# A change to a kernel

A Trainium2 kernel in Tile for eight cores. Each change is traced through the code before it is run; then its result is given, and at the end why.

## The inputs

From the reference program:

~~~python
D_MODEL = 2048
BATCH = 1
SEQ = 512
DEPTH = 1
N_META = 16
GRID_W = 64
Q_BLOCK = 128
HEAD_DIM = 128
MIX_WIDTH = D_MODEL
A_WIDTH = MIX_WIDTH // 2
A_HEADS = A_WIDTH // HEAD_DIM
A_KV_HEADS = 2
A_GROUP = A_HEADS // A_KV_HEADS
B_WIDTH = MIX_WIDTH - A_WIDTH
B_V_DIM = HEAD_DIM
B_QK_DIM = HEAD_DIM // 2
B_HEADS = B_WIDTH // B_V_DIM
ROPE_THETA = 10000.0
NORM_EPS = 1e-6
A_Q_COLS = A_HEADS * HEAD_DIM
A_KV_COLS = A_KV_HEADS * HEAD_DIM
A_GATE_COLS = A_WIDTH
B_QK_COLS = B_HEADS * 2 * B_QK_DIM
B_V_COLS = B_HEADS * B_V_DIM
B_GATE_COLS = B_WIDTH
IN_PROJ_SIZES = (A_Q_COLS, A_KV_COLS, A_KV_COLS, A_GATE_COLS,
                 B_QK_COLS, B_QK_COLS, B_V_COLS, B_GATE_COLS)
IN_PROJ_WIDTH = sum(IN_PROJ_SIZES)
SPLIT_POINTS = tuple(int(c) for c in np.cumsum(IN_PROJ_SIZES)[:-1])
kernel_name = "hybrid_gqa_axial_diffattn_alibi_sandwich"
_drawn_inputs = setup_float32
def setup_float32(seed: int = 0) -> dict:
    key = jax.random.key(0)
    ks = jax.random.split(key, 13)
    f32 = jnp.float32
    return {
        "x": jax.random.normal(ks[0], (BATCH, SEQ, D_MODEL), f32),
        "meta_tokens": jax.random.normal(ks[1], (N_META, D_MODEL), f32),
        "pre_norm_g": 1.0 + 0.02 * jax.random.normal(ks[2], (DEPTH, D_MODEL), f32),
        "w_in": jax.random.normal(ks[3], (DEPTH, D_MODEL, IN_PROJ_WIDTH), f32) * D_MODEL ** -0.5,
        "q_norm_g": 1.0 + 0.02 * jax.random.normal(ks[4], (DEPTH, HEAD_DIM), f32),
        "k_norm_g": 1.0 + 0.02 * jax.random.normal(ks[5], (DEPTH, HEAD_DIM), f32),
        "lambda_q1": 0.1 * jax.random.normal(ks[6], (DEPTH, B_QK_DIM), f32),
        "lambda_k1": 0.1 * jax.random.normal(ks[7], (DEPTH, B_QK_DIM), f32),
        "lambda_q2": 0.1 * jax.random.normal(ks[8], (DEPTH, B_QK_DIM), f32),
        "lambda_k2": 0.1 * jax.random.normal(ks[9], (DEPTH, B_QK_DIM), f32),
        "subln_g": 1.0 + 0.02 * jax.random.normal(ks[10], (DEPTH, B_V_DIM), f32),
        "w_out": jax.random.normal(ks[11], (DEPTH, MIX_WIDTH, D_MODEL), f32) * MIX_WIDTH ** -0.5,
        "post_norm_g": 1.0 + 0.02 * jax.random.normal(ks[12], (DEPTH, D_MODEL), f32),
    }
def setup_float32(seed=0):
    import zlib
    import numpy as np
    out = dict(_drawn_inputs(seed))
    spreads = {}
    factors = {'q_norm_g': 25.986,
     'k_norm_g': 21.807,
     'lambda_q1': 3.014,
     'lambda_k2': 8.0,
     'subln_g': 9.347,
     'post_norm_g': 35.769}
    for name, (base, spread) in spreads.items():
        noise = np.random.default_rng([zlib.crc32(name.encode()), seed]).standard_normal(out[name].shape)
        drawn = base * np.exp(spread * noise) if base else spread * noise
        out[name] = __import__('jax').numpy.asarray(drawn.astype(out[name].dtype))
    for name, factor in factors.items():
        out[name] = (out[name] * factor).astype(out[name].dtype)
    return out
def setup_inputs():
    return {k: jnp.asarray(v).astype(jnp.bfloat16) for k, v in setup_float32(0).items()}
~~~

## The kernel

This version passes the check below.

~~~python
import math
import numpy as np
import concourse.bass as bass
import concourse.tile as tile
from concourse import mybir
from concourse.masks import make_identity
BF = mybir.dt.bfloat16
F32 = mybir.dt.float32
ACT = mybir.ActivationFunctionType
ALU = mybir.AluOpType
AX = mybir.AxisListType
G = [list(range(8))]
EPS = 1e-6
D = 2048
KT = 16
NB = 4
QA, KA, VA, GA, QB, KB, VB, GB = 0, 1024, 1280, 1536, 2560, 3584, 4608, 5632
def input_shard_spec():
    eight = ("core_a", "core_b", "hbm")
    return {"w_out": (None, None, eight), "post_norm_g": (None, eight), "meta_tokens": (eight, None)}
def rope_tables():
    inv = 10000.0 ** (-np.arange(0, 64, 2, dtype=np.float32) / 64.0)
    t = np.arange(512)
    row = (t // 64).astype(np.float32)[:, None] * inv[None]
    col = (t % 64).astype(np.float32)[:, None] * inv[None]
    ang = np.concatenate([row, col], 1)
    both = np.stack([np.cos(ang), np.sin(ang)], 0).astype(np.float32)
    return both.reshape(2, 4, 128, 64).transpose(2, 0, 1, 3).copy()
def kernel(tc, ins, outs):
    nc = tc.nc
    E = mybir.EngineType
    SYNC = mybir.DependencyInfo(mybir.DependencyClass.Sync, mybir.DependencyReason.DATA)
    def after(a, b):
        tc.add_manual_dep(a.ins, b.ins.name, SYNC, reason="order")
    x = ins["x"][0]
    w = ins["w_in"][0].rearrange("(t p) c -> p t c", p=128)
    w_out = ins["w_out"][0].rearrange("(t p) c -> p t c", p=128)
    out = outs[0][0]
    rope_d = nc.inline_tensor(rope_tables(), name="rope_tab")
    slope_d = nc.inline_tensor(
        (-(2.0 ** -(np.arange(8, dtype=np.float32) + 1.0))).reshape(8, 1).astype(np.float32), name="slope_tab"
    )
    with (
        tc.sbuf_pool(name="c", bufs=1) as cp,
        tc.sbuf_pool(name="wk", bufs=2) as wp,
        tc.tile_pool(name="tp", bufs=2, space=bass.MemoryType.PSUM) as tpp,
        tc.tile_pool(name="mm", bufs=3, space=bass.MemoryType.PSUM) as mmp,
        tc.tile_pool(name="sp", bufs=1, space=bass.MemoryType.PSUM) as spp,
    ):
        hs = [cp.tile([128, 4, 64], BF, name=f"hs{c}") for c in range(4)]
        hms = cp.tile([128, KT, 2], BF, name="hms")
        hmr = cp.tile([128, 8, KT, 2], BF, name="hmr")
        hc = [cp.tile([128, 4, 512], BF, name=f"hc{c}") for c in range(4)]
        kvm = cp.tile([128, 5, 64], BF, name="kvm")
        kvall = cp.tile([128, 8, 5, 64], BF, name="kvall")
        obs = [cp.tile([128, 2, 128], BF, name=f"obs{b}") for b in range(2)]
        obr = [cp.tile([128, 8, 2, 128], BF, name=f"obr{b}") for b in range(2)]
        oas = [cp.tile([128, 128], BF, name=f"oas{b}") for b in range(NB)]
        oar = [cp.tile([128, 8, 128], BF, name=f"oar{b}") for b in range(NB)]
        sss = [cp.tile([128, 1], F32, name=f"sss{b}") for b in range(NB)]
        ssr = [cp.tile([128, 8, 1], F32, name=f"ssr{b}") for b in range(NB)]
        fs = [cp.tile([128, 256], BF, name=f"fs{b}") for b in range(NB)]
        fr = [cp.tile([128, 8, 256], BF, name=f"fr{b}") for b in range(NB)]
        shared = hc + [hmr, kvall] + obr + oar + ssr + fr
        with (
            tc.manual_schedule(),
            tc.collective(replica_groups=G, shared_outs=[t[:] for t in shared], sems=len(shared) + 1) as cc,
        ):
            kernel_body(nc, tc, cc, ins, after, x, w, w_out, out, rope_d, slope_d, cp, wp, tpp, mmp, spp,
                        hs, hms, hc, hmr, kvm, kvall, obs, obr, oas, oar, sss, ssr, fs, fr)
def kernel_body(nc, tc, cc, ins, after, x, w, w_out, out, rope_d, slope_d, cp, wp, tpp, mmp, spp,
                hs, hms, hc, hmr, kvm, kvall, obs, obr, oas, oar, sss, ssr, fs, fr):
    sem_i = [0]
    local = cc.sems[-1]
    ninc = nc.gpsimd.remote_dma_broadcast_local_sem_inc
    def bcast(dst, src, pat):
        sem = cc.sems[sem_i[0]]
        sem_i[0] += 1
        inc = cc.remote_dma_broadcast_einops(dst, src, remote_sem=sem, repeat=pat)
        cc.wait_inc(sem, inc, acquire=[dst])
    nc.scalar.preload_act_table_set("natural_log_exp_and_others")
    xs = cp.tile([66, D], BF, name="xs")
    pid = nc.sync.partition_id()
    nc.sync.dma_start(out=xs[0:64, :], in_=x[bass.ds(pid * 64, 64), :])
    nc.scalar.dma_start(out=xs[64:66, :], in_=ins["meta_tokens"][:, :])
    g16 = cp.tile([128, 128], BF, name="g16")
    nc.vector.memset(g16[:], 0.0)
    nc.scalar.dma_start(out=g16[0:16, :], in_=ins["pre_norm_g"][0].rearrange("(t p) -> t p", p=128))
    dpid = nc.vector.partition_id()
    apid = nc.scalar.partition_id()
    wkv = cp.tile([128, KT, 192], BF, name="wkv")
    wq = {n: cp.tile([128, KT, 128], BF, name=f"w{n}") for n in ("kb", "qb", "qa", "gb", "ga")}
    wo = cp.tile([128, KT, 256], BF, name="wo")
    xcol = cp.tile([128, 4, 256], BF, name="xcol")
    kvoff = KA + (pid // 4) * 128 + ((pid // 2) % 2) * 256 + (pid % 2) * 64
    for h in range(2):
        k = slice(8 * h, 8 * h + 8)
        nc.sync.dma_start(out=wkv[:, k, 64:192], in_=w[:, k, bass.ds(VB + pid * 128, 128)])
        nc.sync.dma_start(out=wkv[:, k, 0:64], in_=w[:, k, bass.ds(kvoff, 64)])
    ident = cp.tile([128, 128], BF, name="ident")
    ones = cp.tile([128, 128], BF, name="ones")
    make_identity(nc, ident[:])
    gain = cp.tile([128, 2, 128], BF, name="gain")
    rope = cp.tile([128, 2, 4, 64], F32, name="rope")
    lamv = cp.tile([128, 4, 64], BF, name="lamv")
    subc = cp.tile([128, 1], BF, name="subc")
    slope = cp.tile([128, 1], F32, name="slope")
    pg = cp.tile([128, 256], BF, name="pg")
    mT = cp.tile([128, KT, 128], BF, name="mT")
    nc.gpsimd.memset(mT[:], 0.0)
    nc.gpsimd.memset(ones[:], 1.0)
    epsc = cp.tile([128, 1], F32, name="epsc")
    nc.vector.memset(epsc[:], EPS)
    def rsqrt(dst, src, n):
        t = wp.tile([src.shape[0], src.shape[1]], F32, name="rs_t")
        nc.scalar.activation(t[:], src, ACT.Ln, bias=epsc[0 : src.shape[0], 0:1], scale=1.0 / n)
        nc.scalar.activation(dst, t[:], ACT.Exp, scale=-0.5)
    gT = cp.tile([128, KT], BF, name="gT")
    pt = tpp.tile([128, 128], BF, name="pt")
    nc.tensor.transpose(pt[:], g16[:], ident[:])
    nc.vector.tensor_copy(gT[:], pt[:, 0:KT])
    ssx = cp.tile([66, 2], F32, name="ssx")
    rx = cp.tile([66, 2], F32, name="rx")
    xq = cp.tile([66, 2, 1024], BF, name="xq")
    nc.scalar.activation(xq[:, 0, :], xs[:, 0:1024], ACT.Square, accum_out=ssx[:, 0:1])
    nc.vector.tensor_tensor_reduce(out=xq[:, 1, :], in0=xs[:, 1024:2048], in1=xs[:, 1024:2048], scale=1.0 / D, scalar=EPS, op0=ALU.mult, op1=ALU.add, accum_out=ssx[:, 1:2])
    nc.scalar.activation(rx[:, 0:1], ssx[:, 0:1], ACT.Ln, bias=ssx[:, 1:2], scale=1.0 / D)
    nc.scalar.activation(rx[:, 1:2], rx[:, 0:1], ACT.Exp, scale=-0.5)
    dh = cp.tile([66, 66], BF, name="dh")
    dl = cp.tile([66, 66], BF, name="dl")
    nc.vector.tensor_scalar(out=dh[:], in0=ident[0:66, 0:66], scalar1=rx[:, 1:2], scalar2=None, op0=ALU.mult)
    nc.vector.scalar_tensor_tensor(out=dl[:], in0=ident[0:66, 0:66], scalar=rx[:, 1:2], in1=dh[:], op0=ALU.mult, op1=ALU.subtract)
    ev = None
    for c in range(4):
        pt = tpp.tile([128, 4, 66], F32, name="pt") if c < 2 else mmp.tile([128, 4, 66], F32, name="mm")
        for i in range(4):
            kt = 4 * c + i
            nc.tensor.matmul(pt[:, i, :], lhsT=xs[:, 128 * kt : 128 * kt + 128], rhs=dh[:], start=True, stop=False)
            nc.tensor.matmul(pt[:, i, :], lhsT=xs[:, 128 * kt : 128 * kt + 128], rhs=dl[:], start=False, stop=True)
        ev = nc.vector.tensor_tensor(out=hs[c][:], in0=pt[:, :, 0:64], in1=gT[:, 4 * c : 4 * c + 4].unsqueeze(2).broadcast_to([128, 4, 64]), op=ALU.mult)
        nc.vector.tensor_tensor(out=hms[:, 4 * c : 4 * c + 4, :], in0=pt[:, :, 64:66], in1=gT[:, 4 * c : 4 * c + 4].unsqueeze(2).broadcast_to([128, 4, 2]), op=ALU.mult)
        sem = cc.sems[sem_i[0]]
        sem_i[0] += 1
        inc = 0
        for i in range(4):
            inc += cc.remote_dma_broadcast_einops(hc[c][:, i, :].rearrange("p (r f) -> p r f", r=8), hs[c][:, i, :], remote_sem=sem, repeat="R p f -> S p R f", local_sem=local)
        cc.wait_inc(sem, inc, acquire=[hc[c][:]])
    bcast(hmr[:], hms[:], "R p k f -> S p R k f")
    ld = []
    def load(o, i):
        d = nc.sync.dma_start(out=o, in_=i)
        if len(ld) < 3:
            after(d, ev)
        else:
            after(d, ld[-3])
        ld.append(d)
    load(slope[:], slope_d[bass.ds(pid, 1), 0].partition_broadcast(128))
    load(rope[:], rope_d[:, :, :, :])
    for n, o in (("kb", KB), ("qb", QB), ("gb", GB), ("qa", QA), ("ga", GA)):
        for h in range(2):
            k = slice(8 * h, 8 * h + 8)
            load(wq[n][:, k, :], w[:, k, bass.ds(o + pid * 128, 128)])
        if n == "gb":
            nc.sync.dma_start(out=subc[:], in_=ins["subln_g"][0].rearrange("(p f) -> p f", f=1))
            nc.sync.dma_start(out=pg[:], in_=ins["post_norm_g"][0].partition_broadcast(128))
    for h in range(2):
        load(wo[:, 8 * h : 8 * h + 8, :], w_out[:, 8 * h : 8 * h + 8, :])
    load(xcol[:], x[:, bass.ds(pid * 256, 256)].rearrange("(j p) c -> p j c", p=128))
    nc.gpsimd.dma_start(out=gain[:, 0, :], in_=ins["q_norm_g"][0].partition_broadcast(128))
    nc.gpsimd.dma_start(out=gain[:, 1, :], in_=ins["k_norm_g"][0].partition_broadcast(128))
    for i, n in enumerate(("lambda_q1", "lambda_k1", "lambda_q2", "lambda_k2")):
        nc.gpsimd.dma_start(out=lamv[:, i, :], in_=ins[n][0].partition_broadcast(128))
    dist = cp.tile([128, 912], F32, name="dist")
    biasT = cp.tile([128, 912], F32, name="biasT")
    nc.gpsimd.iota(dist[:], pattern=[[-1, 912]], base=400, channel_multiplier=1, allow_small_or_imprecise_dtypes=True)
    qz = [cp.tile([128, 512], BF, name=f"qz{i}") for i in range(2)]
    nc.gpsimd.memset(qz[0][64:128, :], 0.0)
    nc.gpsimd.memset(qz[1][0:64, :], 0.0)
    nc.gpsimd.tensor_scalar(out=dist[:], in0=dist[:], scalar1=slope[:, 0:1], scalar2=0.0, op0=ALU.mult, op1=ALU.add)
    cg = cp.tile([128, 2, 4, 128], F32, name="cg")
    sg = cp.tile([128, 2, 4, 128], F32, name="sg")
    gq = cp.tile([128, 2, 128], F32, name="gq")
    gn = cp.tile([128, 2, 128], F32, name="gn")
    sc = (1.0 / math.sqrt(128.0), 1.0)
    for i in range(2):
        nc.gpsimd.tensor_scalar(out=gq[:, i, :], in0=gain[:, i, :], scalar1=sc[i], scalar2=0.0, op0=ALU.mult, op1=ALU.add)
        nc.gpsimd.tensor_scalar(out=gn[:, i, :], in0=gain[:, i, :], scalar1=-sc[i], scalar2=0.0, op0=ALU.mult, op1=ALU.add)
        for a in range(2):
            for b in range(2):
                o = slice(64 * a + 32 * b, 64 * a + 32 * b + 32)
                p = slice(64 * a + 32 * (1 - b), 64 * a + 32 * (1 - b) + 32)
                t = slice(32 * a, 32 * a + 32)
                nc.gpsimd.tensor_tensor(out=cg[:, i, :, o], in0=rope[:, 0, :, t], in1=gq[:, i, o].unsqueeze(1).broadcast_to([128, 4, 32]), op=ALU.mult)
                g_ = gn if b == 0 else gq
                nc.gpsimd.tensor_tensor(out=sg[:, i, :, o], in0=rope[:, 1, :, t], in1=g_[:, i, p].unsqueeze(1).broadcast_to([128, 4, 32]), op=ALU.mult)
    vB = cp.tile([128, 5, 128], BF, name="vB")
    kv = spp.tile([128, 3, 512], F32, name="s")
    kvo = [kv[:, j // 2, 192 * (j % 2) : 192 * (j % 2) + 192] for j in range(5)]
    for c in range(4):
        for j in range(4):
            for i in range(4):
                kt = 4 * c + i
                nc.tensor.matmul(kvo[j], lhsT=hc[c][:, i, 128 * j : 128 * j + 128], rhs=wkv[:, kt, :], start=kt == 0 and j % 2 == 0, stop=kt == KT - 1, skip_group_check=True)
    nc.vector.tensor_copy(mT[:, :, 0:16].rearrange("p k (r t) -> p r k t", r=8), hmr[:])
    for kt in range(KT):
        nc.tensor.matmul(kvo[4], lhsT=mT[:, kt, :], rhs=wkv[:, kt, :], start=kt == 0, stop=kt == KT - 1, skip_group_check=True)
    for j in range(5):
        nc.scalar.activation(kvm[:, j, :], kvo[j][:, 0:64], ACT.Copy)
    bcast(kvall[:], kvm[:], "R p j f -> S p R j f")
    cc.wait_inc(local, 16 * ninc, acquire_for_writing=[t[:] for t in hs], block_collective=True)
    for j in range(5):
        nc.vector.tensor_copy(vB[:, j, :], kvo[j][:, 64:192])
    kT = cp.tile([128, 528], BF, name="kT")
    def chpass(n, meta=False, ps=None, half=None):
        if ps is None:
            ps = mmp.tile([128, 512], F32, name="mm")
        pm = mmp.tile([128, 16], F32, name="mm") if meta else None
        for kt in range(KT) if half is None else range(8 * half, 8 * half + 8):
            nc.tensor.matmul(ps[:], lhsT=wq[n][:, kt, :], rhs=hc[kt // 4][:, kt % 4, :], start=kt == 0, stop=kt == KT - 1)
        if meta:
            for kt in range(KT):
                nc.tensor.matmul(pm[:], lhsT=wq[n][:, kt, :], rhs=mT[:, kt, 0:16], start=kt == 0, stop=kt == KT - 1)
        return ps, pm
    ps, pm = chpass("kb", True)
    nc.vector.tensor_copy(kT[:, 0:16], pm[:])
    nc.vector.tensor_copy(kT[:, 16:528], ps[:])
    nc.vector.scalar_tensor_tensor(out=biasT[:], in0=dist[:], scalar=-1.0, in1=dist[:], op0=ALU.mult, op1=ALU.min)
    dots = cp.tile([128, 2], F32, name="dots")
    lamj = cp.tile([128, 64], F32, name="lamj")
    for i in range(2):
        nc.vector.tensor_tensor_reduce(out=lamj[:], in0=lamv[:, 2 * i, :], in1=lamv[:, 2 * i + 1, :], scale=1.0, scalar=0.0, op0=ALU.mult, op1=ALU.add, accum_out=dots[:, i : i + 1])
    elam = cp.tile([128, 2], F32, name="elam")
    nc.scalar.activation(elam[:], dots[:], ACT.Exp)
    nlam = cp.tile([128, 1], F32, name="nlam")
    nc.vector.scalar_tensor_tensor(out=nlam[:], in0=elam[:, 1:2], scalar=-0.2, in1=elam[:, 0:1], op0=ALU.add, op1=ALU.subtract)
    subs = cp.tile([128, 1], F32, name="subs")
    ps, _ = chpass("qb")
    nc.vector.tensor_scalar(out=qz[0][0:64, :], in0=ps[0:64, :], scalar1=0.125, scalar2=None, op0=ALU.mult)
    nc.scalar.activation(qz[1][64:128, :], ps[64:128, :], ACT.Copy, scale=0.125)
    def rope_apply(dst, src, which):
        u = wp.tile([128, 4, 128], F32, name="ru")
        v = wp.tile([128, 4, 128], F32, name="rv")
        nc.gpsimd.tensor_tensor(out=u[:], in0=src, in1=cg[:, which], op=ALU.mult)
        s4 = src.rearrange("p j (a b c) -> p (j a) b c", a=2, b=2)
        v4 = v[:].rearrange("p j (a b c) -> p (j a) b c", a=2, b=2)
        g4 = sg[:, which].rearrange("p j (a b c) -> p (j a) b c", a=2, b=2)
        for i in range(2):
            nc.gpsimd.tensor_tensor(out=v4[:, :, i, :], in0=s4[:, :, 1 - i, :], in1=g4[:, :, i, :], op=ALU.mult)
        nc.gpsimd.tensor_tensor(out=dst, in0=u[:], in1=v[:], op=ALU.add)
    qaT = cp.tile([128, 512], BF, name="qaT")
    qss = cp.tile([128, 4], F32, name="qss")
    qrr = cp.tile([128, 4], F32, name="qrr")
    qn = cp.tile([128, 4, 128], F32, name="qn")
    qr = cp.tile([128, 4, 128], BF, name="qr")
    qst = {}
    def qa_pass(j):
        if j == 0:
            qst["ps"] = mmp.tile([128, 4, 128], F32, name="mm")
        ps = qst["ps"]
        for kt in range(KT):
            nc.tensor.matmul(ps[:, j, :], lhsT=hc[kt // 4][:, kt % 4, 128 * j : 128 * j + 128], rhs=wq["qa"][:, kt, :], start=kt == 0, stop=kt == KT - 1)
    def qa_norm():
        ps = qst["ps"]
        for j in range(4):
            qsq = wp.tile([128, 128], F32, name="qsq")
            nc.scalar.activation(qsq[:], ps[:, j, :], ACT.Square, accum_out=qss[:, j : j + 1])
        rsqrt(qrr[:], qss[:], 128.0)
        nc.vector.tensor_tensor(out=qn[:], in0=ps[:], in1=qrr[:].unsqueeze(2).broadcast_to([128, 4, 128]), op=ALU.mult)
        rope_apply(qr[:], qn[:], 0)
    def qa_xpose():
        pt = tpp.tile([128, 4, 128], BF, name="pt")
        for j in range(4):
            nc.tensor.transpose(pt[:, j, :], qr[:, j, :], ident[:])
        nc.vector.tensor_copy(qaT[:].rearrange("p (j t) -> p j t", j=4), pt[:])
    kaT = cp.tile([128, 528], BF, name="kaT")
    vA = cp.tile([128, 5, 128], BF, name="vA")
    kss = cp.tile([128, 5], F32, name="kss")
    krr = cp.tile([128, 5], F32, name="krr")
    kn = cp.tile([128, 5, 128], F32, name="kn")
    kr = cp.tile([128, 5, 128], BF, name="kr")
    def va_prep():
        g4 = (apid // 4) * 4
        for i in range(2):
            nc.scalar.activation(vA[:, :, 64 * i : 64 * i + 64], kvall[:, bass.ds(g4 + 2 + i, 1), :, :].rearrange("p o j f -> p (o j) f"), ACT.Copy)
    def ka_norm():
        g4 = (apid // 4) * 4
        for j in range(5):
            ksq = wp.tile([128, 2, 64], F32, name="ksq")
            nc.scalar.activation(ksq[:], kvall[:, bass.ds(g4, 2), j, :], ACT.Square, accum_out=kss[:, j : j + 1])
        rsqrt(krr[:], kss[:], 128.0)
    def ka_rope():
        d4 = (dpid // 4) * 4
        for i in range(2):
            nc.vector.tensor_tensor(
                out=kn[:, :, 64 * i : 64 * i + 64],
                in0=kvall[:, bass.ds(d4 + i, 1), :, :].rearrange("p o j f -> p (o j) f"),
                in1=krr[:].unsqueeze(2).broadcast_to([128, 5, 64]),
                op=ALU.mult,
            )
        rope_apply(kr[:, 0:4, :], kn[:, 0:4, :], 1)
        nc.gpsimd.tensor_tensor(out=kr[:, 4, :], in0=kn[:, 4, :], in1=gq[:, 1, :], op=ALU.mult)
    def ka_xpose():
        pt = tpp.tile([128, 5, 128], BF, name="pt")
        for j in range(5):
            nc.tensor.transpose(pt[:, j, :], kr[:, j, :], ident[:])
        nc.vector.tensor_copy(kaT[:, 16:528].rearrange("p (j t) -> p j t", j=4), pt[:, 0:4, :])
        nc.vector.tensor_copy(kaT[:, 0:16], pt[:, 4, 0:16])
    gate = {n: cp.tile([128, 512], BF, name=f"gate_{n}") for n in ("gb", "ga")}
    gtmp = [cp.tile([128, 512], F32, name=f"ge{i}") for i in range(2)]
    def gfin1(n):
        e = gtmp[n == "ga"]
        nc.scalar.activation(e[:], gp[n][:], ACT.Exp, scale=-1.0)
        nc.vector.tensor_scalar(out=e[:], in0=e[:], scalar1=1.0e30, scalar2=1.0, op0=ALU.min, op1=ALU.add)
        nc.scalar.activation(e[:], e[:], ACT.Ln)
        nc.scalar.activation(e[:], e[:], ACT.Exp, scale=-1.0)
    def gfin2(n, scale):
        e = gtmp[n == "ga"]
        if scale is not None:
            nc.vector.scalar_tensor_tensor(out=gate[n][:], in0=gp[n][:], scalar=scale, in1=e[:], op0=ALU.mult, op1=ALU.mult)
        else:
            nc.vector.tensor_tensor(out=gate[n][:], in0=gp[n][:], in1=e[:], op=ALU.mult)
    def xp(a):
        pt = tpp.tile([128, 5, 128], BF, name="pt")
        nc.tensor.transpose(pt[:, 4, :], a[:, 0:128], ident[:])
        for t in range(4):
            nc.tensor.transpose(pt[:, t, :], a[:, 16 + 128 * t : 144 + 128 * t], ident[:])
        aT = wp.tile([128, 5, 128], BF, name="aT")
        nc.vector.tensor_copy(aT[:], pt[:])
        return aT
    def pv(aT, v):
        po = mmp.tile([128, 128], F32, name="mm")
        for t in range(5):
            nc.tensor.matmul(po[:], lhsT=v[:, t, :], rhs=aT[:, t, :], start=t == 0, stop=t == 4)
        return po
    state = {}
    def sb(b):
        q = slice(128 * b, 128 * b + 128)
        s = spp.tile([128, 1536], F32, name="s")
        nc.tensor.matmul(s[:, 0:512], lhsT=qz[0][:, q], rhs=kT[:, 0:512], start=True, stop=True)
        nc.tensor.matmul(s[:, 512:528], lhsT=qz[0][:, q], rhs=kT[:, 512:528], start=True, stop=True)
        nc.tensor.matmul(s[:, 528:1024], lhsT=qz[1][:, q], rhs=kT[:, 0:496], start=True, stop=True, skip_group_check=True)
        nc.tensor.matmul(s[:, 1024:1056], lhsT=qz[1][:, q], rhs=kT[:, 496:528], start=True, stop=True)
        bias = biasT[:, 384 - 128 * b : 384 - 128 * b + 528]
        nm = wp.tile([128, 2], F32, name="nm")
        l = wp.tile([128, 2], F32, name="l")
        p = []
        for i in range(2):
            sbt = wp.tile([128, 528], F32, name=f"sb{i}")
            nc.vector.tensor_tensor_reduce(out=sbt[:], in0=s[:, 528 * i : 528 * i + 528], in1=bias, scale=-1.0, scalar=3.0e38, op0=ALU.add, op1=ALU.min, accum_out=nm[:, i : i + 1])
            pi = wp.tile([128, 528], BF, name=f"p{i}")
            nc.scalar.activation(pi[:], sbt[:], ACT.Exp, bias=nm[:, i : i + 1], scale=-1.0, accum_out=l[:, i : i + 1])
            p.append(pi)
        state["bp", b] = (p, l)
    def smb(b):
        p, l = state["bp", b]
        rl = wp.tile([128, 2], F32, name="rl")
        c2 = wp.tile([128, 1], F32, name="c2")
        nc.vector.reciprocal(rl[:], l[:])
        nc.vector.tensor_scalar(out=c2[:], in0=rl[:, 1:2], scalar1=nlam[:, 0:1], scalar2=None, op0=ALU.mult)
        nc.vector.tensor_scalar(out=p[0][:], in0=p[0][:], scalar1=rl[:, 0:1], scalar2=None, op0=ALU.mult)
        a = wp.tile([128, 528], BF, name="a")
        nc.vector.scalar_tensor_tensor(out=a[:], in0=p[1][:], scalar=c2[:, 0:1], in1=p[0][:], op0=ALU.mult, op1=ALU.add)
        state["b", b] = a
    o2s = [cp.tile([128, 128], BF, name=f"o2{b}") for b in range(NB)]
    oraw = [cp.tile([128, 128], F32, name=f"oraw{b}") for b in range(NB)]
    def tb(b):
        state["bt", b] = xp(state["b", b])
    def pb(b):
        q = slice(128 * b, 128 * b + 128)
        po = pv(state["bt", b], vB)
        nc.scalar.activation(o2s[b][:], po[:], ACT.Square)
        nc.vector.tensor_tensor(out=oraw[b][:], in0=po[:], in1=gate["gb"][:, q], op=ALU.mult)
    def nb(b):
        q = slice(128 * b, 128 * b + 128)
        pss = mmp.tile([128, 128], F32, name="mm")
        nc.tensor.matmul(pss[:], lhsT=ones[:], rhs=o2s[b][:], start=True, stop=True)
        ro = wp.tile([128, 128], F32, name="ro")
        rsqrt(ro[:], pss[:], 128.0)
        nc.gpsimd.tensor_tensor(out=obs[b // 2][:, b % 2, :], in0=oraw[b][:], in1=ro[:], op=ALU.mult)
    def sa(b):
        q = slice(128 * b, 128 * b + 128)
        if b % 2 == 0:
            state["s"] = spp.tile([128, 1536], F32, name="s")
        s = state["s"]
        if b % 2 == 0:
            nc.tensor.matmul(s[:, 0:512], lhsT=qaT[:, q], rhs=kaT[:, 0:512], start=True, stop=True)
            nc.tensor.matmul(s[:, 512:528], lhsT=qaT[:, q], rhs=kaT[:, 512:528], start=True, stop=True)
        else:
            nc.tensor.matmul(s[:, 528:1024], lhsT=qaT[:, q], rhs=kaT[:, 0:496], start=True, stop=True, skip_group_check=True)
            nc.tensor.matmul(s[:, 1024:1056], lhsT=qaT[:, q], rhs=kaT[:, 496:528], start=True, stop=True)
        sr = s[:, 528 * (b % 2) : 528 * (b % 2) + 528]
        nm = wp.tile([128, 1], F32, name="nma")
        l = wp.tile([128, 1], F32, name="la")
        nc.vector.tensor_reduce(out=nm[:], in_=sr, axis=AX.X, op=ALU.max, negate=True)
        p = wp.tile([128, 528], BF, name="pa")
        nc.scalar.activation(p[:], sr, ACT.Exp, bias=nm[:, 0:1], accum_out=l[:])
        state["ap", b] = (p, l)
    def sma(b):
        p, l = state["ap", b]
        rl = wp.tile([128, 1], F32, name="rla")
        nc.vector.reciprocal(rl[:], l[:])
        nc.vector.tensor_scalar(out=p[:], in0=p[:], scalar1=rl[:, 0:1], scalar2=None, op0=ALU.mult)
        state["a", b] = p
    def ta(b):
        state["at", b] = xp(state["a", b])
    def pa(b):
        q = slice(128 * b, 128 * b + 128)
        po = pv(state["at", b], vA)
        nc.vector.tensor_tensor(out=oas[b][:], in0=po[:], in1=gate["ga"][:, q], op=ALU.mult)
        bcast(oar[b][:], oas[b][:], "R p q -> S p R q")
    def op_b(b):
        if b % 2 == 0:
            state["y", b // 2] = mmp.tile([128, 2, 256], F32, name="mm")
        py = state["y", b // 2][:, b % 2, :]
        for r in range(8):
            nc.tensor.matmul(py, lhsT=obr[b // 2][:, r, b % 2, :], rhs=wo[:, 8 + r, :], start=r == 0 and b % 2 == 0, stop=False, skip_group_check=True)
    def op_a(b):
        py = state["y", b // 2][:, b % 2, :]
        for r in range(8):
            nc.tensor.matmul(py, lhsT=oar[b][:, r, :], rhs=wo[:, r, :], start=False, stop=r == 7, skip_group_check=True)
        ysq = wp.tile([128, 256], F32, name="ysq")
        nc.scalar.activation(ysq[:], py, ACT.Square, accum_out=sss[b][:])
        bcast(ssr[b][:], sss[b][:], "R p f -> S p R f")
        yp = wp.tile([128, 256], F32, name="yp")
        nc.vector.tensor_tensor(out=yp[:], in0=py, in1=pg[:], op=ALU.mult)
        state["yp", b] = yp
    def fin(b):
        yss = wp.tile([128, 1], F32, name="yss")
        yr = wp.tile([128, 1], F32, name="yr")
        nc.vector.tensor_reduce(out=yss[:], in_=ssr[b][:, :, 0], axis=AX.X, op=ALU.add)
        rsqrt(yr[:], yss[:], float(D))
        nc.vector.scalar_tensor_tensor(out=fs[b][:], in0=state["yp", b][:], scalar=yr[:, 0:1], in1=xcol[:, b, :], op0=ALU.mult, op1=ALU.add)
        bcast(fr[b][:], fs[b][:], "R p f -> S p R f")
        nc.sync.dma_start(out=out[128 * b : 128 * b + 128, :], in_=fr[b][:].rearrange("p r f -> p (r f)"))
    gp = {}
    def gpiece(n, i):
        if i == 0:
            gp[n] = mmp.tile([128, 512], F32, name="mm")
        for kt in range(4 * i, 4 * i + 4):
            nc.tensor.matmul(gp[n][:], lhsT=wq[n][:, kt, :], rhs=hc[kt // 4][:, kt % 4, :], start=kt == 0, stop=kt == KT - 1)
    gpiece("gb", 0)
    sb(0)
    gpiece("gb", 1)
    gpiece("gb", 2)
    smb(0)
    sb(1)
    gpiece("gb", 3)
    tb(0)
    qa_pass(0)
    nc.vector.tensor_scalar(out=subs[:], in0=subc[:], scalar1=0.8, scalar2=None, op0=ALU.mult)
    gfin1("gb")
    smb(1)
    gfin2("gb", subs[:, 0:1])
    qa_pass(1)
    pb(0)
    sb(2)
    qa_pass(2)
    tb(1)
    nb(0)
    qa_pass(3)
    qa_norm()
    pb(1)
    smb(2)
    gpiece("ga", 0)
    ka_norm()
    sb(3)
    gpiece("ga", 1)
    tb(2)
    ka_rope()
    nb(1)
    bcast(obr[0][:], obs[0][:], "R p h q -> S p R h q")
    gpiece("ga", 2)
    pb(2)
    smb(3)
    va_prep()
    qa_xpose()
    gpiece("ga", 3)
    nb(2)
    tb(3)
    ka_xpose()
    gfin1("ga")
    pb(3)
    sa(0)
    sa(1)
    gfin2("ga", None)
    nb(3)
    bcast(obr[1][:], obs[1][:], "R p h q -> S p R h q")
    sma(0)
    op_b(0)
    ta(0)
    sma(1)
    op_b(1)
    pa(0)
    ta(1)
    sa(2)
    sa(3)
    pa(1)
    op_b(2)
    sma(2)
    op_a(0)
    ta(2)
    sma(3)
    op_a(1)
    pa(2)
    ta(3)
    op_b(3)
    pa(3)
    fin(0)
    op_a(2)
    fin(1)
    op_a(3)
    fin(2)
    fin(3)
~~~

## The check

Each version is built for the chip and then run in the instruction-level simulator with its race detector on. The run must end, and the outputs must be finite and agree with the reference within bounds. A version can fail by a data race, a semaphore race, a deadlock, NaN or inf, wrong values, a read of memory that it has not written, or a refusal by the build. The simulator fills memory that was never written with NaN and refuses most reads of bytes that still belong to an earlier tile. Tile gives a tile its slot at its first write; tiles of one tag take their slots in the order in which the code first writes them, while other ready work may be reordered; a deadlock over slots is found when the kernel is built.

## Change 1, to the kernel above

~~~diff
--- before.py
+++ after.py
@@ -43,6 +43,7 @@
     with (
         tc.sbuf_pool(name="c", bufs=1) as cp,
         tc.sbuf_pool(name="wk", bufs=2) as wp,
+        tc.sbuf_pool(name="w3", bufs=3) as w3,
         tc.tile_pool(name="tp", bufs=2, space=bass.MemoryType.PSUM) as tpp,
         tc.tile_pool(name="mm", bufs=3, space=bass.MemoryType.PSUM) as mmp,
         tc.tile_pool(name="sp", bufs=1, space=bass.MemoryType.PSUM) as spp,
@@ -66,9 +67,9 @@
             tc.manual_schedule(),
             tc.collective(replica_groups=G, shared_outs=[t[:] for t in shared], sems=len(shared) + 1) as cc,
         ):
-            kernel_body(nc, tc, cc, ins, after, x, w, w_out, out, rope_d, slope_d, cp, wp, tpp, mmp, spp,
+            kernel_body(nc, tc, cc, ins, after, x, w, w_out, out, rope_d, slope_d, cp, wp, w3, tpp, mmp, spp,
                         hs, hms, hc, hmr, kvm, kvall, obs, obr, oas, oar, sss, ssr, fs, fr)
-def kernel_body(nc, tc, cc, ins, after, x, w, w_out, out, rope_d, slope_d, cp, wp, tpp, mmp, spp,
+def kernel_body(nc, tc, cc, ins, after, x, w, w_out, out, rope_d, slope_d, cp, wp, w3, tpp, mmp, spp,
                 hs, hms, hc, hmr, kvm, kvall, obs, obr, oas, oar, sss, ssr, fs, fr):
     sem_i = [0]
     local = cc.sems[-1]
@@ -156,7 +157,7 @@
         ld.append(d)
     load(slope[:], slope_d[bass.ds(pid, 1), 0].partition_broadcast(128))
     load(rope[:], rope_d[:, :, :, :])
-    for n, o in (("kb", KB), ("qb", QB), ("gb", GB), ("qa", QA), ("ga", GA)):
+    for n, o in (("kb", KB), ("qb", QB), ("qa", QA), ("gb", GB), ("ga", GA)):
         for h in range(2):
             k = slice(8 * h, 8 * h + 8)
             load(wq[n][:, k, :], w[:, k, bass.ds(o + pid * 128, 128)])
@@ -210,33 +211,6 @@
     cc.wait_inc(local, 16 * ninc, acquire_for_writing=[t[:] for t in hs], block_collective=True)
     for j in range(5):
         nc.vector.tensor_copy(vB[:, j, :], kvo[j][:, 64:192])
-    kT = cp.tile([128, 528], BF, name="kT")
-    def chpass(n, meta=False, ps=None, half=None):
-        if ps is None:
-            ps = mmp.tile([128, 512], F32, name="mm")
-        pm = mmp.tile([128, 16], F32, name="mm") if meta else None
-        for kt in range(KT) if half is None else range(8 * half, 8 * half + 8):
-            nc.tensor.matmul(ps[:], lhsT=wq[n][:, kt, :], rhs=hc[kt // 4][:, kt % 4, :], start=kt == 0, stop=kt == KT - 1)
-        if meta:
-            for kt in range(KT):
-                nc.tensor.matmul(pm[:], lhsT=wq[n][:, kt, :], rhs=mT[:, kt, 0:16], start=kt == 0, stop=kt == KT - 1)
-        return ps, pm
-    ps, pm = chpass("kb", True)
-    nc.vector.tensor_copy(kT[:, 0:16], pm[:])
-    nc.vector.tensor_copy(kT[:, 16:528], ps[:])
-    nc.vector.scalar_tensor_tensor(out=biasT[:], in0=dist[:], scalar=-1.0, in1=dist[:], op0=ALU.mult, op1=ALU.min)
-    dots = cp.tile([128, 2], F32, name="dots")
-    lamj = cp.tile([128, 64], F32, name="lamj")
-    for i in range(2):
-        nc.vector.tensor_tensor_reduce(out=lamj[:], in0=lamv[:, 2 * i, :], in1=lamv[:, 2 * i + 1, :], scale=1.0, scalar=0.0, op0=ALU.mult, op1=ALU.add, accum_out=dots[:, i : i + 1])
-    elam = cp.tile([128, 2], F32, name="elam")
-    nc.scalar.activation(elam[:], dots[:], ACT.Exp)
-    nlam = cp.tile([128, 1], F32, name="nlam")
-    nc.vector.scalar_tensor_tensor(out=nlam[:], in0=elam[:, 1:2], scalar=-0.2, in1=elam[:, 0:1], op0=ALU.add, op1=ALU.subtract)
-    subs = cp.tile([128, 1], F32, name="subs")
-    ps, _ = chpass("qb")
-    nc.vector.tensor_scalar(out=qz[0][0:64, :], in0=ps[0:64, :], scalar1=0.125, scalar2=None, op0=ALU.mult)
-    nc.scalar.activation(qz[1][64:128, :], ps[64:128, :], ACT.Copy, scale=0.125)
     def rope_apply(dst, src, which):
         u = wp.tile([128, 4, 128], F32, name="ru")
         v = wp.tile([128, 4, 128], F32, name="rv")
@@ -305,6 +279,37 @@
             nc.tensor.transpose(pt[:, j, :], kr[:, j, :], ident[:])
         nc.vector.tensor_copy(kaT[:, 16:528].rearrange("p (j t) -> p j t", j=4), pt[:, 0:4, :])
         nc.vector.tensor_copy(kaT[:, 0:16], pt[:, 4, 0:16])
+    kT = cp.tile([128, 528], BF, name="kT")
+    def chpass(n, meta=False, ps=None, half=None):
+        if ps is None:
+            ps = mmp.tile([128, 512], F32, name="mm")
+        pm = mmp.tile([128, 16], F32, name="mm") if meta else None
+        for kt in range(KT) if half is None else range(8 * half, 8 * half + 8):
+            nc.tensor.matmul(ps[:], lhsT=wq[n][:, kt, :], rhs=hc[kt // 4][:, kt % 4, :], start=kt == 0, stop=kt == KT - 1)
+        if meta:
+            for kt in range(KT):
+                nc.tensor.matmul(pm[:], lhsT=wq[n][:, kt, :], rhs=mT[:, kt, 0:16], start=kt == 0, stop=kt == KT - 1)
+        return ps, pm
+    ps, pm = chpass("kb", True)
+    nc.vector.tensor_copy(kT[:, 0:16], pm[:])
+    nc.vector.tensor_copy(kT[:, 16:528], ps[:])
+    nc.vector.scalar_tensor_tensor(out=biasT[:], in0=dist[:], scalar=-1.0, in1=dist[:], op0=ALU.mult, op1=ALU.min)
+    dots = cp.tile([128, 2], F32, name="dots")
+    lamj = cp.tile([128, 64], F32, name="lamj")
+    for i in range(2):
+        nc.vector.tensor_tensor_reduce(out=lamj[:], in0=lamv[:, 2 * i, :], in1=lamv[:, 2 * i + 1, :], scale=1.0, scalar=0.0, op0=ALU.mult, op1=ALU.add, accum_out=dots[:, i : i + 1])
+    elam = cp.tile([128, 2], F32, name="elam")
+    nc.scalar.activation(elam[:], dots[:], ACT.Exp)
+    nlam = cp.tile([128, 1], F32, name="nlam")
+    nc.vector.scalar_tensor_tensor(out=nlam[:], in0=elam[:, 1:2], scalar=-0.2, in1=elam[:, 0:1], op0=ALU.add, op1=ALU.subtract)
+    subs = cp.tile([128, 1], F32, name="subs")
+    ps, _ = chpass("qb")
+    ka_norm()
+    ka_rope()
+    va_prep()
+    qa_pass(0)
+    nc.vector.tensor_scalar(out=qz[0][0:64, :], in0=ps[0:64, :], scalar1=0.125, scalar2=None, op0=ALU.mult)
+    nc.scalar.activation(qz[1][64:128, :], ps[64:128, :], ACT.Copy, scale=0.125)
     gate = {n: cp.tile([128, 512], BF, name=f"gate_{n}") for n in ("gb", "ga")}
     gtmp = [cp.tile([128, 512], F32, name=f"ge{i}") for i in range(2)]
     def gfin1(n):
@@ -324,7 +329,7 @@
         nc.tensor.transpose(pt[:, 4, :], a[:, 0:128], ident[:])
         for t in range(4):
             nc.tensor.transpose(pt[:, t, :], a[:, 16 + 128 * t : 144 + 128 * t], ident[:])
-        aT = wp.tile([128, 5, 128], BF, name="aT")
+        aT = w3.tile([128, 5, 128], BF, name="aT")
         nc.vector.tensor_copy(aT[:], pt[:])
         return aT
     def pv(aT, v):
@@ -341,13 +346,13 @@
         nc.tensor.matmul(s[:, 528:1024], lhsT=qz[1][:, q], rhs=kT[:, 0:496], start=True, stop=True, skip_group_check=True)
         nc.tensor.matmul(s[:, 1024:1056], lhsT=qz[1][:, q], rhs=kT[:, 496:528], start=True, stop=True)
         bias = biasT[:, 384 - 128 * b : 384 - 128 * b + 528]
-        nm = wp.tile([128, 2], F32, name="nm")
-        l = wp.tile([128, 2], F32, name="l")
+        nm = w3.tile([128, 2], F32, name="nm")
+        l = w3.tile([128, 2], F32, name="l")
         p = []
         for i in range(2):
             sbt = wp.tile([128, 528], F32, name=f"sb{i}")
             nc.vector.tensor_tensor_reduce(out=sbt[:], in0=s[:, 528 * i : 528 * i + 528], in1=bias, scale=-1.0, scalar=3.0e38, op0=ALU.add, op1=ALU.min, accum_out=nm[:, i : i + 1])
-            pi = wp.tile([128, 528], BF, name=f"p{i}")
+            pi = w3.tile([128, 528], BF, name=f"p{i}")
             nc.scalar.activation(pi[:], sbt[:], ACT.Exp, bias=nm[:, i : i + 1], scale=-1.0, accum_out=l[:, i : i + 1])
             p.append(pi)
         state["bp", b] = (p, l)
@@ -358,7 +363,7 @@
         nc.vector.reciprocal(rl[:], l[:])
         nc.vector.tensor_scalar(out=c2[:], in0=rl[:, 1:2], scalar1=nlam[:, 0:1], scalar2=None, op0=ALU.mult)
         nc.vector.tensor_scalar(out=p[0][:], in0=p[0][:], scalar1=rl[:, 0:1], scalar2=None, op0=ALU.mult)
-        a = wp.tile([128, 528], BF, name="a")
+        a = w3.tile([128, 528], BF, name="a")
         nc.vector.scalar_tensor_tensor(out=a[:], in0=p[1][:], scalar=c2[:, 0:1], in1=p[0][:], op0=ALU.mult, op1=ALU.add)
         state["b", b] = a
     o2s = [cp.tile([128, 128], BF, name=f"o2{b}") for b in range(NB)]
@@ -369,32 +374,30 @@
         q = slice(128 * b, 128 * b + 128)
         po = pv(state["bt", b], vB)
         nc.scalar.activation(o2s[b][:], po[:], ACT.Square)
-        nc.vector.tensor_tensor(out=oraw[b][:], in0=po[:], in1=gate["gb"][:, q], op=ALU.mult)
+        nc.vector.tensor_copy(oraw[b][:], po[:])
     def nb(b):
         q = slice(128 * b, 128 * b + 128)
         pss = mmp.tile([128, 128], F32, name="mm")
         nc.tensor.matmul(pss[:], lhsT=ones[:], rhs=o2s[b][:], start=True, stop=True)
         ro = wp.tile([128, 128], F32, name="ro")
         rsqrt(ro[:], pss[:], 128.0)
+        nc.gpsimd.tensor_tensor(out=oraw[b][:], in0=oraw[b][:], in1=gate["gb"][:, q], op=ALU.mult)
         nc.gpsimd.tensor_tensor(out=obs[b // 2][:, b % 2, :], in0=oraw[b][:], in1=ro[:], op=ALU.mult)
-    def sa(b):
-        q = slice(128 * b, 128 * b + 128)
-        if b % 2 == 0:
-            state["s"] = spp.tile([128, 1536], F32, name="s")
-        s = state["s"]
-        if b % 2 == 0:
-            nc.tensor.matmul(s[:, 0:512], lhsT=qaT[:, q], rhs=kaT[:, 0:512], start=True, stop=True)
-            nc.tensor.matmul(s[:, 512:528], lhsT=qaT[:, q], rhs=kaT[:, 512:528], start=True, stop=True)
-        else:
-            nc.tensor.matmul(s[:, 528:1024], lhsT=qaT[:, q], rhs=kaT[:, 0:496], start=True, stop=True, skip_group_check=True)
-            nc.tensor.matmul(s[:, 1024:1056], lhsT=qaT[:, q], rhs=kaT[:, 496:528], start=True, stop=True)
-        sr = s[:, 528 * (b % 2) : 528 * (b % 2) + 528]
-        nm = wp.tile([128, 1], F32, name="nma")
-        l = wp.tile([128, 1], F32, name="la")
-        nc.vector.tensor_reduce(out=nm[:], in_=sr, axis=AX.X, op=ALU.max, negate=True)
-        p = wp.tile([128, 528], BF, name="pa")
-        nc.scalar.activation(p[:], sr, ACT.Exp, bias=nm[:, 0:1], accum_out=l[:])
-        state["ap", b] = (p, l)
+    def sa(pair):
+        s = spp.tile([128, 1536], F32, name="s")
+        q = [slice(128 * b, 128 * b + 128) for b in (2 * pair, 2 * pair + 1)]
+        nc.tensor.matmul(s[:, 0:512], lhsT=qaT[:, q[0]], rhs=kaT[:, 0:512], start=True, stop=True)
+        nc.tensor.matmul(s[:, 512:528], lhsT=qaT[:, q[0]], rhs=kaT[:, 512:528], start=True, stop=True)
+        nc.tensor.matmul(s[:, 528:1024], lhsT=qaT[:, q[1]], rhs=kaT[:, 0:496], start=True, stop=True, skip_group_check=True)
+        nc.tensor.matmul(s[:, 1024:1056], lhsT=qaT[:, q[1]], rhs=kaT[:, 496:528], start=True, stop=True)
+        for i in range(2):
+            sr = s[:, 528 * i : 528 * i + 528]
+            nm = w3.tile([128, 1], F32, name="nma")
+            l = w3.tile([128, 1], F32, name="la")
+            nc.vector.tensor_reduce(out=nm[:], in_=sr, axis=AX.X, op=ALU.max, negate=True)
+            p = w3.tile([128, 528], BF, name="pa")
+            nc.scalar.activation(p[:], sr, ACT.Exp, bias=nm[:, 0:1], accum_out=l[:])
+            state["ap", 2 * pair + i] = (p, l)
     def sma(b):
         p, l = state["ap", b]
         rl = wp.tile([128, 1], F32, name="rla")
@@ -421,7 +424,7 @@
         ysq = wp.tile([128, 256], F32, name="ysq")
         nc.scalar.activation(ysq[:], py, ACT.Square, accum_out=sss[b][:])
         bcast(ssr[b][:], sss[b][:], "R p f -> S p R f")
-        yp = wp.tile([128, 256], F32, name="yp")
+        yp = cp.tile([128, 256], F32, name=f"yp{b}")
         nc.vector.tensor_tensor(out=yp[:], in0=py, in1=pg[:], op=ALU.mult)
         state["yp", b] = yp
     def fin(b):
@@ -438,76 +441,70 @@
             gp[n] = mmp.tile([128, 512], F32, name="mm")
         for kt in range(4 * i, 4 * i + 4):
             nc.tensor.matmul(gp[n][:], lhsT=wq[n][:, kt, :], rhs=hc[kt // 4][:, kt % 4, :], start=kt == 0, stop=kt == KT - 1)
-    gpiece("gb", 0)
     sb(0)
-    gpiece("gb", 1)
-    gpiece("gb", 2)
+    qa_pass(1)
+    qa_pass(2)
     smb(0)
     sb(1)
-    gpiece("gb", 3)
-    tb(0)
-    qa_pass(0)
-    nc.vector.tensor_scalar(out=subs[:], in0=subc[:], scalar1=0.8, scalar2=None, op0=ALU.mult)
-    gfin1("gb")
-    smb(1)
-    gfin2("gb", subs[:, 0:1])
-    qa_pass(1)
-    pb(0)
-    sb(2)
-    qa_pass(2)
-    tb(1)
-    nb(0)
     qa_pass(3)
     qa_norm()
+    tb(0)
+    gpiece("gb", 0)
+    smb(1)
+    pb(0)
+    gpiece("gb", 1)
+    sb(2)
+    ka_xpose()
+    tb(1)
+    gpiece("gb", 2)
     pb(1)
+    gpiece("gb", 3)
     smb(2)
+    nc.vector.tensor_scalar(out=subs[:], in0=subc[:], scalar1=0.8, scalar2=None, op0=ALU.mult)
+    sb(3)
+    gfin1("gb")
+    qa_xpose()
+    tb(2)
     gpiece("ga", 0)
-    ka_norm()
-    sb(3)
-    gpiece("ga", 1)
-    tb(2)
-    ka_rope()
+    gfin2("gb", subs[:, 0:1])
+    pb(2)
+    smb(3)
+    nb(0)
     nb(1)
     bcast(obr[0][:], obs[0][:], "R p h q -> S p R h q")
+    gpiece("ga", 1)
+    sa(0)
+    tb(3)
     gpiece("ga", 2)
-    pb(2)
-    smb(3)
-    va_prep()
-    qa_xpose()
+    pb(3)
+    nb(2)
     gpiece("ga", 3)
-    nb(2)
-    tb(3)
-    ka_xpose()
     gfin1("ga")
-    pb(3)
-    sa(0)
-    sa(1)
-    gfin2("ga", None)
+    sma(0)
+    sma(1)
     nb(3)
     bcast(obr[1][:], obs[1][:], "R p h q -> S p R h q")
-    sma(0)
+    ta(0)
+    ta(1)
+    gfin2("ga", None)
     op_b(0)
-    ta(0)
-    sma(1)
     op_b(1)
     pa(0)
-    ta(1)
-    sa(2)
-    sa(3)
     pa(1)
+    sa(1)
     op_b(2)
+    op_a(0)
+    op_a(1)
     sma(2)
-    op_a(0)
+    sma(3)
     ta(2)
-    sma(3)
-    op_a(1)
-    pa(2)
     ta(3)
     op_b(3)
+    pa(2)
     pa(3)
     fin(0)
     op_a(2)
+    op_a(3)
     fin(1)
-    op_a(3)
     fin(2)
     fin(3)
~~~

### Trace

1. The diff in order.
 - A new SBUF pool `w3` (bufs=3) is passed into `kernel_body`.
 - The `wq` load order puts qa before gb.
 - The kT/chpass/lambda/qz block moves below the `ka_xpose` definition. `ka_norm()`, `ka_rope()`, `va_prep()` and `qa_pass(0)` now sit between `chpass("qb")` and the two qz writes.
 - Tags aT, nm, l, p0, p1, a, nma, la and pa move from `wp` to `w3`.
 - `pb` copies `po` into `oraw`, and `nb` multiplies `oraw` by the gb gate on GpSimd.
 - `sa` takes a pair and fills both halves of one "s" tile.
 - `yp` becomes four tiles in `cp`.
 - The final call sequence is reordered.

2. Names. `ka_norm`, `ka_rope`, `va_prep`, `qa_pass` and `rope_apply` are defined above the moved block, and their buffers (kss, krr, kn, kr, vA, qst) stand beside them. `cg`, `sg` and `gq` were built earlier. `gate`, `gp` and `state` are used only by later calls. `ps, _ = chpass("qb")` is not overwritten by `qa_pass(0)`, because `ps` there is local. No unbound name appears.

3. Does the early read of `kvall` precede its arrival? `bcast(kvall[:], kvm[:], ...)` with its `cc.wait_inc(sem, inc, acquire=[dst])` is traced before the kb pass, so the ACT and DVE reads follow the acquire. The send needs only `kvm`, written by ACT right after the kv matmuls. No core's send waits on its own `kvall`, so there is no cycle across cores. ACT then does the qz[1] write later than before, which costs time only.

4. Loads. The chain `after(d, ld[-3])` depends on position alone. `subc` and `pg` still load in the gb trip, and `subs` and `pg` are read later through tracked tiles. Closed.

5. "mm" slots (3), in the order of first writes: kb ps, kb pm, qb ps, qa, gb, po0, po1, ga, po2, pss0, pss1, po3, pss2, pss3, y0, pa0, pa1, y1, pa2, pa3.
 - At qa: kb ps and pm are already copied into kT and qb is live, so a slot is free.
 - At gb: qb's reads are traced, and qa is live until `qa_norm`, which precedes `gpiece("gb", 0)`.
 - At po0: gb is live, and qa and qb are released or on the way.
 - At ga: gb is still live, since `gfin2("gb")` comes after `gpiece("ga", 0)`. Could ga need gb's slot? po0 and po1 are each read by the Square and the `tensor_copy` in `pb`, both before ga, so two slots come free. If slots rotated strictly, ga would get gb's slot, and PE would wait for `gfin2` on DVE. The work ahead of `gfin2` on DVE (the `tb(2)` copy) needs only PE work before ga, so even that has no engine cycle.
 - Strict rotation is also excluded by the old order: y0, po, po, then `op_b(2)` would need y0's slot before `op_a(1)`. The allocator therefore takes any free slot.

6. The rest of "mm". At pb(2), gb is released by `gfin2`, and ga is held until `gfin2("ga")`. po2, pss0, pss1, po3, pss2 and pss3 pass through the two other slots, each read before the next need. At y0 ga is done. With y0 live, pa0 and pa1 take two slots. y1 takes pa0's once `oas[0]` is written. `op_a(0)` and `op_a(1)` finish y0 before pa(2). At most three are live, so no deadlock over slots is found here.

7. "s" (bufs=1, three banks): kv, sb(0..3), sa(0), sa(1). sb(0) needs the kvm and vB copies, which are traced earlier. Each sb's readers are the two DVE reduces, which need no later PE work. In `sa` the four matmuls write columns 0–1055 before the reads. Half 0 lies in 0–527 and half 1 in 528–1055, all written. The matmul at 528–1023 uses `start=True` in bank 1, whose columns 512–527 belong to a finished group. The Trainium skill's PSUM page says first_mm clears the bits and not the data, so those scores stay. sa(1) follows sma(0), sma(1) and the exps of sa(0). Closed.

8. `w3` lifetimes. pa0 and pa1 come from sa(0), pa2 and pa3 from sa(1). The fourth needs pa0, released by the transposes of `ta(0)`, which comes earlier. p0/p1 go sb(0), smb(0), sb(1), smb(1) and so on, at most two live. aT: ta(0), ta(1), pa(0), pa(1), two live. `tp` tiles are copied out at once inside `xp`, `ka_xpose` and `qa_xpose`.

9. The `nb` change. Is `gate["gb"]` written before nb(0)? The order is `gfin1("gb")`, `gfin2("gb", ...)`, pb(2), smb(3), nb(0): yes. Both new GpSimd operands are in SBUF, so the ban on PSUM for that engine is respected; `po` is copied by DVE. The in-place multiply keeps each partition on its own core. The product po·gate·ro is unchanged.

10. Data order for pair a. `qa_pass(1..3)` follows pass 0. All four share one bank, and each group ends before the next `start`. `qa_norm` comes after pass 3, `ka_xpose` after `ka_rope`, and `qa_xpose` before sa(0). kaT, qaT and vA are written before use.

11. y banks. op_b(0) starts the bank. op_b(1) follows with cleared bits on its own columns and overwrites. op_a(0) and op_a(1) then accumulate. For y1, op_b(2), op_b(3), op_a(2) and op_a(3) do the same. No second start falls between.

12. Semaphores. Broadcasts are now hc×4, hmr, kvall, obr0, obr1, oar0, oar1, ssr0, ssr1, oar2, oar3, fr0, ssr2, ssr3, fr1, fr2, fr3: 20, matching `len(shared)`, with `cc.sems[-1]` kept for local. Every core runs the same order, each send needing only earlier ones. yp0–yp3 have their own tiles, so fin(0) after op_a(1) keeps its data.

13. Space. In `cp`: the shared group is about 61.8 KB and the rest about 99.6 KB with the four yp. `wp` comes to about 23 KB, and `w3` to 3·(4·1056+1280+small) ≈ 17 KB. The sum is near 201 KB, against about 208 KiB usable; about 11 KB remain. PSUM is 2+3+3 = 8 banks, unchanged.

14. Weighing. No fault was met. The riskiest place is `gpiece("ga", 0)` taking an mm slot while gb is still live; it closes on the earlier Square and `nc.vector.tensor_copy(oraw[b][:], po[:])`, which free po0 and po1. The forecast is that the version runs and agrees with the reference.

Verdict before the run: it passes the check (chance of passing: 85 in 100).

### Result

The version passed the check.

## Why change 1 passed

A near version deadlocked:

~~~text
concourse.bass_interp.DeadlockException: Deadlock detected!
Tile yp_1079 (needed by I-1080, InstTensorTensor from kernel.py::427) is waiting for a slot of tag 'yp' (without tag= or offset=, a tile's tag is its name) of pool 'wk' (bufs=2); all of that tag's slots are held by yp_1065, yp_993.
If the tiles on a line above must be live at the same time, raise bufs= for their tag or give some of them another tag.
Core 0, ins I-1083, InstTensorReduce from kernel.py::432 deadlocked waiting for instruction I-1080, InstTensorTensor from kernel.py::427 to start in instruction I-1083
[cut]
~~~

From that version to this one (the hunks that bear on the fault; 6 others are left out):

~~~diff
--- before.py
+++ after.py
@@ -424,5 +425,5 @@
         nc.scalar.activation(ysq[:], py, ACT.Square, accum_out=sss[b][:])
         bcast(ssr[b][:], sss[b][:], "R p f -> S p R f")
-        yp = wp.tile([128, 256], F32, name="yp")
+        yp = cp.tile([128, 256], F32, name=f"yp{b}")
         nc.vector.tensor_tensor(out=yp[:], in0=py, in1=pg[:], op=ALU.mult)
         state["yp", b] = yp
~~~

The place most easily broken is `yp`. Change 1 turns the tail into `fin(0)`, `op_a(2)`, `op_a(3)`, `fin(1)`. When `op_a(3)` writes its tile, `fin(0)` has freed the tile of `op_a(0)`, but `op_a(1)`'s still awaits `fin(1)` and `op_a(2)`'s awaits `fin(2)`. Two slots cannot hold the third tile. `yp = cp.tile([128, 256], F32, name=f"yp{b}")` gives each block its own tile.

The near version kept `wp.tile(..., name="yp")`, with bufs=2. Its message says `yp_1079`, needed by the InstTensorTensor I-1080, waits while `yp_1065` and `yp_993` hold both slots, and that the InstTensorReduce I-1083 waits for I-1080. These are likely the tiles of `op_a(3)`, `op_a(2)` and `op_a(1)`, with I-1083 the reduce of `fin(1)`. Both instructions are VectorE work, and the skill pages give VectorE a strict FIFO queue. The body runs inside `tc.manual_schedule()`, so VectorE issues its instructions in the written order, and the reduce that leads to the release stands behind the write that needs it.

The rule comes from the message: tiles of a tag live together need as many slots. The passing kernel had two slots but called `fin(1)` before `op_a(3)`. The printed part of the message names no `w3` tag. Nothing from the deadlocked build reaches a chip.

The trace in hindsight. The forecast was right. Step 12 decided it with "yp0–yp3 have their own tiles", but it spoke only of data kept; no step counted `yp` lifetimes against two slots, and the fault averted is a deadlock. Step 5 is false in "in the order of first writes: kb ps": two [128, 4, 66] "mm" tiles, for c = 2 and 3, are written earlier; both are read by DVE at once, so the finding stands. Step 14 called `gpiece("ga", 0)` the riskiest place, whereas the near run broke at `yp`. The recounts of 20 broadcasts, eight PSUM banks, about 61.8 KB shared and about 17 KB of `w3` hold. The pass settles step 5's slot doubts, including its inference that slots do not rotate strictly.

To carry over. When reordered calls put a producer ahead of the consumer that releases an older tile of the same tag, count that tag's live tiles at each first write against bufs, and see whether the releasing instruction queues behind that write on the same engine.
